# A change to a kernel

A Trainium2 kernel in raw Bass. Each change is traced through the code before it is run; then its result is given, and at the end why.

## The inputs

From the reference program:

~~~python
D_MODEL = 1024
BATCH = 1
SEQ = 256
DEPTH = 2
N_A_LAYERS = DEPTH // 2
N_B_LAYERS = DEPTH - N_A_LAYERS
RMS_EPS = 1e-6
RET_HEADS = D_MODEL // 256
RET_QK_DIM = D_MODEL // RET_HEADS
RET_V_DIM = 2 * D_MODEL // RET_HEADS
RET_IN_WIDTH = 6 * D_MODEL
RET_CHUNK = 128
RET_ROT_BASE = 10000.0
GN_EPS = 1e-6
ATT_HEADS = 16
ATT_HEAD_DIM = D_MODEL // ATT_HEADS
DIL_GROUPS = ((128, 1), (512, 4), (2048, 16))
N_GROUPS = 3
ATT_BLOCK = 128
ROPE_THETA = 500000.0
ROPE_DIMS = ATT_HEAD_DIM // 4
Q_WIDTH = N_GROUPS * ATT_HEADS * ATT_HEAD_DIM
D_FF = 2816
CONV_WIDTH = 3
MEM_LEN = 256
EPS = 1e-6
GLA_HEADS = 4
GLA_DV = 96
GLA_DK = 48
GLA_QK = GLA_HEADS * GLA_DK
GLA_WIDTH = GLA_HEADS * GLA_DV
GLA_GATE_RANK = 16
GLA_TAU = 16.0
GLA_CHUNK = 64
CONV_WIDTH_2 = 256
CONV_K = 3
MLA_HEADS = 6
MLA_NOPE = 64
MLA_ROPE = 32
MLA_V = 64
MLA_Q_RANK = 256
MLA_KV_RANK = 256
MLA_WIDTH = MLA_HEADS * MLA_V
ROPE_BASE = 10000.0
Q_BLOCK = 128
D_MIX = GLA_WIDTH + CONV_WIDTH_2 + MLA_WIDTH
def setup_inputs(seed=0):
    out = dict(first_inputs(seed))
    for name, value in second_inputs(seed + 1).items():
        if name != "x":
            out[name + "_2"] = value
    return out
def setup_inputs(seed=0):
    import zlib
    import numpy as np
    out = dict(_drawn_inputs(seed))
    spreads = {}
    factors = {'kv_norm': 3.264,
     'norm_ffn_post': 2.89,
     'ffn_conv_b': 2.833,
     'norm_mix_2': 4.492,
     'gla_b_gate_2': 44.078,
     'gla_norm_2': 64.0,
     'mla_q_norm_2': 8.0,
     'mla_kv_norm_2': 8.0,
     'norm_xattn_2': 29.041,
     'norm_mem_2': 27.652,
     'norm_final_2': 7.945}
    for name, (base, spread) in spreads.items():
        noise = np.random.default_rng([zlib.crc32(name.encode()), seed]).standard_normal(out[name].shape)
        drawn = base * np.exp(spread * noise) if base else spread * noise
        out[name] = __import__('jax').numpy.asarray(drawn.astype(out[name].dtype))
    for name, factor in factors.items():
        out[name] = (out[name] * factor).astype(out[name].dtype)
    return out
~~~

## The kernel

This version passes the check below. Parts that the changes do not touch are left out, as marked.

~~~python
from contextlib import ExitStack
import numpy as np
import concourse.bass as bass
from concourse import mybir
ALU = mybir.AluOpType
ACT = mybir.ActivationFunctionType
F32 = mybir.dt.float32
F32R = mybir.dt.float32r
I32 = mybir.dt.int32
AX_X = mybir.AxisListType.X
P = 128
SEQ = 256
NT = SEQ // P
# ... lines 14 to 18 left out
ATT_HEADS, ATT_HD, GROUPS = 16, 64, ((128, 1), (512, 4), (2048, 16))
NG = len(GROUPS)
ROPE_DIMS = ATT_HD // 4
PAIRS = ATT_HEADS // 2
PLACES = ((0, 0), (0, 1), (1, 1), (0, 2), (1, 2), (1, 0))
CLASSES = 2 * NT
CLS = SEQ // CLASSES
assert all(d == 1 or d % CLASSES == 0 for w, d in GROUPS)
DIL_W = SEQ + 2 * CLS
V_PLACES = tuple((h, g) for g in range(NG) for h in range(2))
PW = 2 * NG * ATT_HD
ITEMS = 2 * NG
# ... lines 31 to 35 left out
GLA_H, GLA_DK, GLA_DV, GLA_C, GLA_RANK, GLA_TAU = 4, 48, 96, 64, 16, 16.0
# ... lines 37 to 52 left out
CUT = np.cumsum((0,) + SPLITS)
# ... lines 54 to 58 left out
def weight_blocks():
# ... lines 60 to 74 left out
    gw = ATT_HEADS * ATT_HD
    for b in range(PAIRS):
        at = lambda places: np.concatenate([r(ATT_HD) + g * gw + (2 * b + h) * ATT_HD for h, g in places])
        cols = at(PLACES)
# ... lines 79 to 83 left out
    part = lambda *ps: np.concatenate([r(CUT[p], CUT[p + 1]) for p in ps])
    pairs = lambda p, q: np.concatenate([r(P) + CUT[s] + u * P for u in range(2) for s in (p, q)])
    mem = r(MEM_H * MEM_HD)
    for l in range(DEPTH):
        blocks.append(("block", "mem_wk_2", l, mem, r(KD)))
        for cols in (part(9, 10), part(0, 1, 3), part(2)):
# ... lines 90 to 94 left out
        for cols in (part(11, 12), part(4), pairs(5, 7), pairs(6, 8)):
# ... lines 96 to 103 left out
    chunks, starts, at = [], [], 0
# ... lines 105 to 120 left out
def shape_tables():
# ... lines 122 to 133 left out
    place = np.concatenate([keys for halves in classes for keys in halves])
    def mask(g, queries, keys):
        window, dil = GROUPS[g]
        dist = queries[:, None] - keys[None, :]
        return np.where((dist >= 0) & (dist % dil == 0) & (dist <= window), f(0), f(NEG)).astype(f)
    masks = []
    for qt in range(NT):
        masks.append(mask(0, place[qt * P:(qt + 1) * P], place))
        masks.append(np.concatenate([np.concatenate([mask(g, own, own) for g in ((1, 2), (2, 1))[c]], axis=1)
                                     for c, own in enumerate(classes[qt])], axis=0))
# ... lines 144 to 149 left out
    causal = [np.where((tok[:, None] + qt * P) >= np.arange((qt + 1) * P)[None, :], f(0), f(NEG)).astype(f) for qt in range(NT)]
    same = (tok[:, None] // GLA_C) == (tok[None, :] // GLA_C)
    upto = (same & (tok[:, None] <= tok[None, :])).astype(f)
    after = (same & (tok[:, None] > tok[None, :])).astype(f)
# ... lines 154 to 156 left out
def hybrid_stack(nc, x_in, wstream, cols_d, rows_in, gate_in, mem_in, pos_in, ident_d, ret_in, dil_in, sec_in, out):
# ... lines 158 to 161 left out
    with ctx:
# ... lines 163 to 202 left out
        bank = ctx.enter_context(nc.psum_tensor("bank", [P, 4, 512], F32))
# ... lines 204 to 230 left out
        d_t = cut(3072, ITEMS, SEQ)
        d_p = [cut(4608 + i * NT * DIL_W, NT * DIL_W) for i in range(2)]
        d_pt = [cut(6912 + i * NT * DIL_W, NT * DIL_W) for i in range(2)]
# ... lines 234 to 236 left out
        d_mask = tables[:, 0:NT * DIL_W]
        dcos = tables[:, NT * DIL_W:NT * DIL_W + DIL_ROPE].rearrange("p (a b) -> p a b", b=ROPE_DIMS)
        dsin = tables[:, NT * DIL_W + DIL_ROPE:NT * DIL_W + 2 * DIL_ROPE].rearrange("p (a b) -> p a b", b=ROPE_DIMS)
# ... lines 240 to 262 left out
        upto, after = tables[:, 384:512], tables[:, 512:640]
# ... lines 264 to 290 left out
        rstd_spread, spread_out = sem("rstd_spread"), sem("spread_out")
        x_half, gv_ready = sem("x_half"), sem("gv_ready")
        row_hi, row_lo = sem("row_hi"), sem("row_lo")
        rstd_step = sem("rstd_step")
        x_ready, post_ready = sem("x_ready"), sem("post_ready")
        dve_step, act_step = sem("dve_step"), sem("act_step")
        rotated = sem("rotated")
        scored, mixed = sem("scored"), sem("mixed")
        masked, z_ready = sem("masked"), sem("z_ready")
        cross_out, conv_done, gelu_done = sem("cross_out"), sem("conv_done"), sem("gelu_done")
        gate_scaled, conv_base = sem("gate_scaled"), sem("conv_base")
        ffn_eps_ready = sem("ffn_eps_ready")
        gv_hi, gv_lo = sem("gv_hi"), sem("gv_lo")
        roped, qk_turned, qk_out = sem("roped"), sem("qk_turned"), sem("qk_out")
        max_ready, exp_done, p_turned = sem("max_ready"), sem("exp_done"), sem("p_turned")
        pt_act, pt_dve = sem("pt_by_act"), sem("pt_by_dve")
        gate_weighed, gate_turned, pair_out = sem("gate_weighed"), sem("gate_turned"), sem("pair_out")
        gated, gated_hi, gated_lo = sem("gated"), sem("gated_hi"), sem("gated_lo")
        p_scaled = sem("p_scaled")
        p_weighed, pair_mixed = sem("p_weighed"), sem("pair_mixed")
        rope_ready, rope_sin, rope_tab = sem("rope_ready"), sem("rope_sin"), sem("rope_tab")
        pool_init = sem("pool_init")
        gla_pe, gla_act, gla_dve = sem("gla_pe"), sem("gla_act"), sem("gla_dve")
        conv_act, conv_pool, conv_hi = sem("conv_act"), sem("conv_pool"), sem("conv_hi")
        mem_turned, mem_hi, mem_lo = sem("mem_turned"), sem("mem_hi"), sem("mem_lo")
        q_half, qh_out = sem("q_half"), sem("qh_out")
        q_hi, q_lo = sem("q_hi"), sem("q_lo")
        o_split = sem("o_split")
        conv_lo, gate_ready = sem("conv_lo"), sem("gate_ready")
        stored = sem("stored")
        gained, scaled = sem("gained"), sem("scaled")
        class Walk:
            def __init__(self):
                self.chunk = self.block = 0
                self.n = {}
                self.by = [{"a": 0, "v": 0}, {"a": 0, "v": 0}]
            def up(self, what, k=1):
                self.n[what] = self.n.get(what, 0) + k
                return self.n[what]
            def at(self, what):
                return self.n.get(what, 0)
            def next_block(self, reader):
                p = self.block % 2
                before = dict(self.by[p])
                self.block += 1
                self.by[p][reader] += 1
                return p, self.by[p][reader], before
        def part_count(c, at):
            return sum(len(ps) - 1 for ps in FIRST_PARTS[:c]) + FIRST_PARTS[c].index(at) + 1
        def mla_at(l):
            return ATT_HEADS + l * (MLA_H + MEM_H)
        def eb_pt(l):
            return ATT_HEADS + (l + 1) * MLA_H + l * MEM_H
        post_scratch = cut(10000, NT, D)
        LAST = ATT_HEADS - 1
        def dil_banks(n):
            b = 2 if n == LAST else 0
            return bank[:, b:b + 2, :].rearrange("p a b -> p (a b)")
        def in_place(rows):
            return rows.rearrange("p (r j) -> p r j", r=CLASSES)
        def by_class(rows):
            return rows.rearrange("p (j r) -> p r j", r=CLASSES)
        def mixed_bank(b):
            return bank[:, 0 if b == PAIRS - 1 else 3, 0:SEQ]
        def mix_bank(h):
            return 0 if h == MEM_H - 1 else 3
        def mix_base(l):
            return RET_HEADS + (l + 1) * MLA_H + l * MEM_H
        block = ctx.enter_context(nc.Block())
        @block.sync
        def _(sp):
            sp.dma_start(ident[:, :], ident_d).then_inc(ident_in, 16)
            for t in range(NT):
                sp.dma_start(x[:, t, :], x_in[t * P:(t + 1) * P, :]).then_inc(x_in_sem[t], 16)
            n = 0
            for c, cuts in enumerate(FIRST_PARTS):
                src = wstream[starts[c]:starts[c] + P * width[c]].rearrange("(p n) -> p n", p=P)
                for a, b in zip(cuts, cuts[1:]):
                    sp.dma_start(raw[:, c, a:b], src[:, a:b]).then_inc(w_landed[c] if b == CW else part_in[n], 16)
                    n += 1
            def load(c, ahead=0, offset=0):
                if c >= RAW:
                    sp.wait_ge(lo_ready, ahead + (c - RAW + 1))
                src = wstream[bass.ds(offset + starts[c], P * width[c])].rearrange("(p n) -> p n", p=P)
                sp.dma_start(raw[:, c % RAW, 0:width[c]], src).then_inc(w_landed[c % RAW], 16)
            for c in range(len(FIRST_PARTS), RAW):
                load(c)
            sp.dma_start(cols[:, DEPTH * KD:], cols_d[:, DEPTH * KD:]).then_inc(cols_in_sem, 16)
            sp.dma_start(tables[:, :], ret_in).then_inc(ret_tables_in, 16)
            sp.dma_start(wgate[:, :], gate_in).then_inc(small_in, 16)
            sp.dma_start(posi[:, :], pos_in).then_inc(small_in, 16)
            c = RAW
            while c < NCH:
                same = next((n for n in range(c, NCH) if width[n] != width[c]), NCH) - c
                rounds = same // RAW if c >= RAW else 0
                if rounds >= 2:
                    with sp.Fori(0, rounds) as i:
                        for m in range(RAW):
                            load(c + m, i * RAW, i * (RAW * P * width[c]))
                    c += rounds * RAW
                else:
                    load(c)
                    c += 1
            for t in range(NT):
                sp.wait_ge(x_ready, NT * 4 + t + 1)
                first = D // 2 if t else 0
                sp.dma_start(out[t * P:(t + 1) * P, first:D], xn[:, t, first:D]).then_inc(stored, 16)
            sp.wait_ge(stored, 16 * (NT + 1))
        @block.gpsimd
        def _(pool):
            w = Walk()
            mem_rows = mem_in.rearrange("(t p) d -> p t d", p=P)
            pool.memset(xn[:, 0, 0:P], 1.0).then_inc(seeded, 1)
            pool.memset(half, -0.5).then_inc(pool_init, 1)
            pool.memset(ones, 1.0).then_inc(pool_init, 1)
            pool.memset(g_lr[0:GLA_RANK + 1, :], 1.0).then_inc(pool_init, 1)
            pool.wait_ge(pool_init, 3)
            def inverse_root(out, n, signal, key):
                pool.wait_ge(rstd_step, w.up("step"))
                pool.tensor_tensor(out, var_eps[:, 0:n], half[:, 0:n], ALU.pow).then_inc(signal, 1)
                pool.wait_ge(signal, w.up(key))
            def rsqrt(done, count, sums, out, scale, signal=rstd_ready, key="rstd", eps=EPS):
                n = sums.shape[1]
# ... lines 414 to 450 left out
            pool.dma_start(tables[:, 0:NT * DIL_W + 2 * DIL_ROPE], dil_in).then_inc(tables_in, 16)
# ... lines 452 to 467 left out
            for h in range(MLA_H):
                scale_gates(1, 2 * ROPE_AT + 3 + h, 2 * ROPE_AT + 4 + h)
                for s in (slice(0, MROPE // 2), slice(MROPE // 2, MROPE)):
# ... lines 471 to 506 left out
        def _(pe):
# ... lines 508 to 519 left out
            def in_order(rows, t):
                return rows[:, t * P:(t + 1) * P]
            def first_tokens(reader, last_turned, tile=in_order):
                p = begin_block(reader)
                wd = len(chunks[w.chunk][2])
                for half in range(2):
# ... lines 526 to 528 left out
                    for step, s in (("high", 0), ("high", 1), ("low", 0), ("high", 2), ("low", 1), ("high", 3), ("low", 2), ("low", 3)):
                        k = 4 * half + s
                        (high_row if step == "high" else low_row)(k)
                        sl = slice(s * wd, (s + 1) * wd)
# ... lines 533 to 543 left out
            def tokens(reader, hi, lo, k0=0, lhs_ready=None, between=(), tile=in_order):
# ... lines 545 to 550 left out
                while k < left:
# ... lines 552 to 554 left out
                    for s in range(len(ks)):
                        if lhs_ready is not None and s % 2 == 0:
                            lhs_ready(k, k + 2)
                        sl = slice(s * wd, (s + 1) * wd)
# ... lines 559 to 567 left out
            def features(reader, hi, lo, k0=0, lhs_ready=None, between=()):
                p = begin_block(reader)
                between = list(between)
                for k in range(0, KD, 4):
# ... lines 572 to 575 left out
                    for s in range(4):
# ... lines 577 to 593 left out
                        for f in range(4):
                            sl = slice(s * 512 + f * P, s * 512 + (f + 1) * P)
# ... lines 596 to 604 left out
            def up_tile(held=None, between=(), merged=True):
# ... lines 606 to 610 left out
                if held is not None:
                    order = [("low", k) for k in range(3)] + [i for k in range(KD - 3) for i in (("high", k), ("low", k + 3))] + [("high", k) for k in range(KD - 3, KD)]
                    for step, k in order:
                        (high_row if step == "low" else low_row)(k)
                        for f in range(2):
                            sl = slice((2 * k + f) * P, (2 * k + f + 1) * P)
# ... lines 617 to 626 left out
                if merged:
                    for k in range(KD):
                        for f in range(2):
                            sl = slice((2 * k + f) * P, (2 * k + f + 1) * P)
                            pe.matmul(pair[:, p, f, SEQ:2 * SEQ], wlo[:, slot, sl], ahi[:, k, :], start=k == 0, stop=False, skip_group_check=True)
                for k in range(KD):
                    both = ahl[:, k, :, :].rearrange("p c s -> p (c s)")
                    for f in range(2):
                        sl = slice((2 * k + f) * P, (2 * k + f + 1) * P)
# ... lines 636 to 644 left out
            def to_model(hi, lo, tiles, first, last, into=None, between=(), tile_ready=None, second_free=None):
# ... lines 646 to 656 left out
                for i, (s, nb, t) in enumerate(todo):
# ... lines 658 to 663 left out
                    sl = slice(s * D + nb * 512, s * D + (nb + 1) * 512)
                    tk = slice(t * P, (t + 1) * P)
# ... lines 666 to 770 left out
            def spread_phases():
# ... lines 772 to 774 left out
                for t in range(NT):
                    for c in range(2):
                        for part in range(NT):
                            rows = slice(c * CLS + part * CLS // NT, c * CLS + (part + 1) * CLS // NT)
                            mm = pe.matmul(bank[rows, 0, t:t + 1], of_class[:, :, 2 * t + c], x_rstd[:, part:part + 1], start=True, stop=True,
                                           tile_position=(0, rows.start))
# ... lines 781 to 815 left out
                features("v", ahi, alo, lhs_ready=ready, between=() if h else [nothing, nothing, nothing, spread_rows])
                if h:
                    ret_scores(h - 1)
                tokens("a", ahi, alo)
                p = (w.block - 1) % 2
                r_vpair[h] = (p, w.by[p]["a"])
                if h:
                    ret_mix(h - 1)
                tokens("a", ahi, alo)
                if h:
                    ret_turn(h - 1)
            second_free = []
            into = summed_in_pairs(second_free)
            base = w.at("turn") - 2 * (RET_HEADS - 1)
            last = RET_HEADS - 1
            follow = {0: lambda: ret_scores(last), 1: lambda: ret_mix(last), 3: lambda: ret_turn(last)}
            for i in range(RET_KT // 2):
                pe.wait_ge(turned_lo, base + i + 1)
                to_model(bhi, blo, (2 * i, 2 * i + 1), i == 0, i == RET_KT // 2 - 1, into, second_free=None if i else second_free)
                follow.get(i, nothing)()
            def ffn(l):
                held = []
                turn_rows(added, (4, 9, 0), held=held)
                base = w.at("gv")
                for j in range(UPS + 1):
                    if j < UPS:
                        up_tile(held[0] if j == 0 else None)
                        up_tile(between=() if j else [nothing, nothing, spread_rows], merged=j < UPS - 1)
                    if l and j == MEM_AT:
                        mem_turn(0, 0)
                    if j:
                        i = j - 1
                        to_model(bhi, blo, (2 * (i % 4), 2 * (i % 4) + 1), i == 0, i == UPS - 1,
                                 tile_ready=lambda s: pe.wait_ge(gv_lo, base + 2 * i + s + 1))
                    if l and j == MEM_AT:
                        mem_turn(0, 1)
                w.up("gv", FF_TILES)
            ffn(0)
            def dil_turn(b):
                pe.wait_ge(roped, 4 * (b + 1))
                if b:
                    pe.wait_ge(pt_act, 2 * b)
                    pe.wait_ge(pt_dve, 2 * b)
                for r in range(3):
                    for i in range(2):
                        src, tile = (d_k, 2 * r + i) if 2 * r + i < 3 else (d_q, 2 * r + i - 3)
                        for t in range(NT):
                            mm = pe.transpose(bank[:, r, (i * NT + t) * P:(i * NT + t + 1) * P],
                                              src[:, t, tile * P:(tile + 1) * P], ident[:, :])
                    mm.then_inc(qk_turned, 1)
            def dil_scores(b, h):
                n = 2 * b + h
                flat = dil_banks(n)
                if h == 0:
                    pe.wait_ge(qk_out, 3 * (b + 1))
                elif n < LAST:
                    pe.wait_ge(pt_act, n)
                    pe.wait_ge(pt_dve, n)
# ... lines 874 to 891 stand in the diff
                pe.wait_ge(p_weighed, 2 * (n + 1))
                for qt in range(NT):
                    for s in range(0, DIL_W, P):
                        mm = pe.transpose(dil_banks(n)[:, qt * 512 + s:qt * 512 + s + P], d_p[n % 2][:, qt * DIL_W + s:qt * DIL_W + s + P], ident[:, :])
                mm.then_inc(p_turned, 1)
            def dil_mix(b):
                pe.wait_ge(pt_act, 2 * (b + 1))
                pe.wait_ge(pt_dve, 2 * (b + 1))
                pe.wait_ge(drained_a[d_vpair[b][0]], d_vpair[b][1])
                if b and b < PAIRS - 1:
                    pe.wait_ge(o_split, b)
                v = d_v[b % 2]
                out_t = [mixed_bank(b)[h * ATT_HD:(h + 1) * ATT_HD, :] for h in range(2)]
                pt = [d_pt[h].rearrange("p (q c) -> p q c", q=NT) for h in range(2)]
                for kt in range(NT):
                    for h in range(2):
                        pe.matmul(out_t[h].rearrange("p (q c) -> p q c", q=NT), v[:, kt, h * ATT_HD:(h + 1) * ATT_HD],
                                  pt[h][:, :, kt * P:(kt + 1) * P], start=kt == 0, stop=False, skip_group_check=True)
                for qt in range(NT):
                    for c in range(2):
                        for h in range(2):
                            item = slice(P + c * P + h * ATT_HD, P + c * P + (h + 1) * ATT_HD)
                            own = slice(qt * P + c * CLS, qt * P + (c + 1) * CLS)
                            mm = pe.matmul(out_t[h][:, own], v[:, qt, item], pt[h][:, qt, SEQ + c * CLS:SEQ + (c + 1) * CLS], start=False,
                                           stop=(qt, c) == (NT - 1, 1), skip_group_check=True)
                mm.then_inc(pair_mixed, 1)
            aside = next_pair()
            keep_warm(aside, 18)
            pe.wait_ge(post_ready, 2 + 4)
            held = []
            turn_rows(added, (0, 2, 0), aside, held)
            d_vpair = {}
            for b in range(PAIRS):
                at = {i: nothing for i in range(12)}
                if b == 0:
                    at[5] = spread_phases
                if b:
                    c = b - 1
                    at[2] = lambda c=c: dil_turn(c)
                    at[4] = lambda c=c: dil_scores(c, 0)
                    at[7] = lambda c=c: dil_pturn(c, 0)
                    at[9] = lambda c=c: dil_scores(c, 1)
                if b >= 2:
                    at[0] = lambda c=b - 2: dil_pturn(c, 1)
                    at[2] = lambda c=b - 2: (dil_mix(c), dil_turn(c + 1))
                steps = [at[i] for i in range(12)]
                if b == 0:
                    first_tokens("a", held[0])
                else:
                    tokens("a", bhi, blo, between=steps[0:4])
                tokens("a", bhi, blo, between=steps[4:8])
                p = (w.block - 1) % 2
                d_vpair[b] = (p, w.by[p]["a"])
                if b == 0:
                    pe.wait_ge(q_lo, KD)
                tokens("a", ahi, alo, between=steps[8:12])
            c = PAIRS - 1
            second_free = []
# ... lines 950 to 956 left out
            def dil_out(i, t, nb, ending=None):
                slot = (w.chunk + i // 2) % RING
                sl = slice(i % 2 * D + nb * 512, i % 2 * D + (nb + 1) * 512)
                k, tk = KD + 4 + i, slice(t * P, (t + 1) * P)
# ... lines 961 to 990 left out
            for l in range(DEPTH):
# ... lines 992 to 1022 left out
                def half_of(h):
                    return slice(h % 2 * GLA_HALF, h % 2 * GLA_HALF + GLA_DK)
                def gla_sums():
# ... lines 1026 to 1029 left out
                    for h in range(GLA_H):
                        for i, c in enumerate((1, 2)):
                            rows = slice((c % 2) * GLA_C, (c % 2 + 1) * GLA_C)
                            mm = pe.matmul(bank[half_of(h), 3 - i, h // 2:h // 2 + 1], g_la[rows, c // 2, h * GLA_DK:(h + 1) * GLA_DK],
                                           ones[rows, :], start=True, stop=True)
# ... lines 1035 to 1045 left out
                def gla_scores():
                    pe.wait_ge(gla_act, ga + 6)
                    pe.wait_ge(gla_dve, gd + 6)
                    for pr in range(GLA_PAIRS):
                        for t in range(NT):
                            for j in range(2):
                                i, tk = pr * NT + t, slice(t * P, (t + 1) * P)
# ... lines 1053 to 1055 left out
                def gla_states():
                    pe.wait_ge(*gv_done)
                    for c, h in [(c, 2 * pr + j) for pr in range(GLA_PAIRS) for j in range(2) for c in (0, 1)] + [(2, h) for h in range(GLA_H)]:
                        if (c, h) == (2, 0):
                            pe.wait_ge(gla_dve, gd + 8)
                        rows = slice((c % 2) * GLA_C, (c % 2 + 1) * GLA_C)
                        mm = pe.matmul(bank[half_of(h), (2, 3, 1)[c], h // 2 * GLA_DV:(h // 2 + 1) * GLA_DV],
                                       g_E3[rows, c // 2, h * GLA_DK:(h + 1) * GLA_DK],
                                       m_gv[rows, c // 2, h * GLA_DV:(h + 1) * GLA_DV], start=True, stop=True)
# ... lines 1065 to 1106 left out
                def mla_mix(h):
# ... lines 1108 to 1114 left out
                    for kt in range(NT):
                        for j in range(2):
                            vs = slice((2 * a + j) * MV, (2 * a + j + 1) * MV)
                            queries = slice(at + kt * P, at + SEQ)
# ... lines 1119 to 1197 left out
                for half in range(2):
                    for i in range(2):
                        c = w.chunk + i
                        pe.wait_ge(lo_ready, c + 1)
                        for s in range(4):
# ... lines 1203 to 1205 left out
                            for f in range(2):
                                sl = slice(s * 512 + (2 * half + f) * P, s * 512 + (2 * half + f + 1) * P)
# ... lines 1208 to 1253 left out
        def _(act):
# ... lines 1255 to 1275 left out
            def used(k):
                for _ in range(k):
                    split_hi(w.chunk)
                    w.chunk += 1
                act.wait_ge(chunk_used, w.chunk)
            def passed():
                w.chunk += 1
                act.wait_ge(chunk_used, w.chunk)
            def catch_up():
                split_hi(w.chunk - 1)
# ... lines 1286 to 1305 left out
            def turn_out(dst, tiles, gain, src=None, each=False, classes=False):
                g = w.up("turn") - 1
                act.wait_ge(turned, g + 1)
                for i, k in enumerate(tiles):
                    for hi, gcol in zip(dst, gain):
                        o, rows = hi[0][:, hi[1] + k, :], src[:, i * SEQ:(i + 1) * SEQ]
                        if classes:
                            o, rows = in_place(o), by_class(rows)
                        mm = act.activation(o, rows, ACT.Copy, scale=1.0 if gcol is None else cols[:, gcol + k:gcol + k + 1])
# ... lines 1315 to 1442 left out
                        gv_high(i)
                    if i == FF_TILES - 1:
                        used(1)
                    if l and i == 2 * MEM_AT + 1:
                        passed()
                        mem_out(0, 1)
                        catch_up()
                post_squares()
            ffn(0)
            w.up("x_rstd", NT)
            rows_out([(bhi, 0)], [COLS["kv_norm"]], True, True)
            catch_up()
            for k in range(KD):
                if k % 2 == 0:
                    act.wait_ge(turned_lo, w.at("turn") - KD // 2 + k // 2 + 1)
                ins = act.activation(in_place(ahi[:, k, :]), by_class(bank[:, k // 2, (k % 2) * SEQ:(k % 2 + 1) * SEQ]), ACT.Copy,
                               scale=cols[:, COLS["norm_mix_pre"] + KD + k:COLS["norm_mix_pre"] + KD + k + 1])
                if k % 2:
                    ins.then_inc(q_hi, 1)
            row_squares(added)
            def qk_copy(b):
                for r in range(3):
                    act.wait_ge(qk_turned, 3 * b + r + 1)
                    act.activation(d_t[:, 2 * r:2 * r + 2, :], bank[:, r, :], ACT.Copy).then_inc(qk_out, 1)
            def dil_exp(b, h):
                n = 2 * b + h
                act.wait_ge(max_ready, n + 1)
                shift, total = (last_nmx, last_den) if n == LAST else (nmx, den)
                for qt, sl in enumerate((slice(0, DIL_W), slice(DIL_W, 2 * DIL_W))):
                    act.activation(d_p[n % 2][:, sl], d_p[n % 2][:, sl], ACT.Exp, bias=shift[:, qt:qt + 1],
                                   scale=ATT_HD ** -0.5, accum_out=total[:, qt:qt + 1]).then_inc(exp_done, 1)
            def dil_pt(b, h):
                n = 2 * b + h
                act.wait_ge(p_turned, n + 1)
                act.activation(d_pt[n % 2][:, 0:DIL_W], dil_banks(n)[:, 0:DIL_W], ACT.Copy).then_inc(pt_act, 1)
            def read_values(v):
                p, n, _ = w.next_block("a")
                low, high = slice(0, CLS), slice(CLS, P)
                for t in range(NT):
                    act.activation(v[low, t, 0:2 * P], pair[low, p, t, 0:2 * P], ACT.Copy, scale=ph_rstd[low, t:t + 1]).then_inc(act_step, 1)
                    act.activation(v[high, t, :].rearrange("p (a d) -> p a d", a=3)[:, 0:3:2, :],
                                   pair[high, p, t, 0:2 * P].rearrange("p (a d) -> p a d", a=2), ACT.Copy,
                                   scale=ph_rstd[high, t:t + 1]).then_inc(act_step, 1)
                    act.activation(v[high, t, P:2 * P], pair[low, p, t, 2 * P:3 * P], ACT.Copy, scale=ph_rstd[low, t:t + 1]).then_inc(act_step, 1)
                    ins = act.activation(v[low, t, 2 * P:3 * P], pair[high, p, t, 2 * P:3 * P], ACT.Copy, scale=ph_rstd[high, t:t + 1])
                    ins.then_inc(drained_a[p] if t == NT - 1 else act_step, 1)
            for b in range(PAIRS):
                c = b - 1
                if b >= 2:
                    dil_pt(b - 2, 1)
                used(1)
                if b:
                    qk_copy(c)
                used(1)
                if b == 0:
                    used(1)
                    act.wait_ge(rstd_spread, w.up("spread"))
                    act.activation(ph_rstd, bank[:, 0, 0:NT], ACT.Copy).then_inc(spread_out, 1)
                    act.wait_ge(spread_out, w.at("spread"))
# ... lines 1502 to 1513 stand in the diff
                passed()
                read_block(d_q, PW, scale=ph_rstd)
                catch_up()
            c = PAIRS - 1
            dil_pt(c - 1, 1)
            qk_copy(c)
            used(1)
            dil_exp(c, 0)
            dil_exp(c, 1)
            used(1)
            dil_pt(c, 0)
            w.chunk += 1
            dil_pt(c, 1)
            post_squares(in_pairs=True)
            w.up("x_rstd", NT)
            ffn(1)
            w.up("x_rstd", NT)
            def summed(t):
                if t == 1:
                    w.chunk += 1
                p, n, _ = w.next_block("v")
                act.wait_ge(drained_v[p], n)
            for l in range(DEPTH):
                row_squares(added if l == 0 else summed)
                catch_up()
                passed()
                catch_up()
                rows_out([(ahi, 0)], [COLS["norm_mix_2"] + l * KD])
                passed()
                p, n, _ = w.next_block("a")
                act.activation(e_kT.rearrange("p (a b) m -> p a (b m)", a=2), pair[:, p, :, :], ACT.Copy).then_inc(drained_a[p], 1)
                catch_up()
                used(1)
                act.wait_ge(rope_tab, 4 * MLA_H)
                spread_row(squared=True)
                passed()
                x_scale_ready()
                p, n, _ = w.next_block("v")
                for s in range(2):
                    for t in range(NT):
                        i = s * NT + t
                        sl = slice(s * RANK, (s + 1) * RANK)
                        act.activation(m_cn[:, t, sl], pair[:, p, t, sl], ACT.Square, scale=x_rstd[:, t:t + 1], accum_out=sq_sum[:, i:i + 1]).then_inc(ssq_ready, 1)
                catch_up()
                used(1)
                passed()
                read_block(m_gqk, 400, scale=x_rstd)
                turn_out([(bhi, 0)], (0, 1), [COLS["mla_q_norm_2"] + l * 2], bank[:, 0, :])
                turn_out([(bhi, 5)], (0, 1), [COLS["mla_kv_norm_2"] + l * 2], bank[:, 1, :])
                catch_up()
                passed()
                act.wait_ge(gla_pe, 7 * l + 1)
                act.activation(g_lr[0:GLA_RANK, :], bank[0:GLA_RANK, 2, 0:SEQ], ACT.Copy).then_inc(gla_act, 1)
                catch_up()
                act.activation(warm_exp, ones, ACT.Exp).then_inc(act_step, 1)
                passed()
                read_block(m_gv, GV, scale=x_rstd)
                catch_up()
# ... lines 1572 to 1599 left out
                both = slice(0, GLA_HALF + GLA_DK)
# ... lines 1601 to 1617 left out
                def mla(g):
# ... lines 1619 to 1625 left out
                    if 0 <= g - 1 < MLA_H:
                        h = g - 1
                        act.wait_ge(max_ready, mla_at(l) + h + 1)
                        for qt, sl in enumerate((slice(0, P), slice(P, 384))):
                            act.activation(m_p[h % 2][:, sl], m_p[h % 2][:, sl], ACT.Exp, bias=nmx[:, qt:qt + 1],
                                           scale=MQK ** -0.5, accum_out=den[:, qt:qt + 1]).then_inc(exp_done, 1)
# ... lines 1632 to 1748 left out
        def _(dve):
# ... lines 1750 to 1758 left out
            def used(k):
                for _ in range(k):
                    split_lo(w.chunk)
                    w.chunk += 1
                dve.wait_ge(chunk_used, w.chunk)
            def passed():
                w.chunk += 1
                dve.wait_ge(chunk_used, w.chunk)
            def catch_up():
                split_lo(w.chunk - 1)
# ... lines 1769 to 1789 left out
            def add_post(in_pairs=False):
# ... lines 1791 to 1822 left out
                for i in range(4):
                    if i == 2:
                        dve.wait_ge(*done[1])
                    sl = slice(i * D // 4, (i + 1) * D // 4)
# ... lines 1827 to 1951 left out
            def rope_angles():
# ... lines 1953 to 1964 left out
                for part in (c1, c2, c3):
                    step(dve.scalar_tensor_tensor(ang, turns, -part, ang, ALU.mult, ALU.add))
# ... lines 1967 to 1995 left out
                            dve.wait_ge(spread_out, w.up("spread"))
                            dve.wait_ge(drained_v[p], n)
                        step(dve.tensor_tensor(gate, pair[:, p, 0, 0:SEQ] if i else ug, rstd_row[:, :], ALU.mult))
                        step(dve.tensor_scalar(cv, gate, cols[:, at + 2:at + 3], cols[:, at + 3:at + 4], ALU.mult, ALU.add))
                    step(dve.scalar_tensor_tensor(cv[:, 1:SEQ], gate[:, 0:SEQ - 1], cols[:, at + 1:at + 2], cv[:, 1:SEQ], ALU.mult, ALU.add))
                    dve.scalar_tensor_tensor(cv[:, 2:SEQ], gate[:, 0:SEQ - 2], cols[:, at:at + 1], cv[:, 2:SEQ], ALU.mult, ALU.add).then_inc(conv_done, 1)
                    if i:
                        gv_low(i - 1)
                    if i == FF_TILES - 1:
                        dve.wait_ge(gelu_done, w.up("ff"))
                        dve.tensor_tensor(gv, gl, pair[:, p, 1, 0:SEQ], ALU.mult).then_inc(drained_v[p], 1)
                    if l and i == 7:
                        rope_angles()
                        dve.wait_ge(mem_rstd_ready, 1)
                        mem_scale(0)
                    if l and i == 2 * MEM_AT + 1:
                        mem_out(0, 0)
                        catch_up()
                    if i == FF_TILES - 1:
                        gv_low(i)
                    if l and i == 2 * MEM_AT + 1:
                        passed()
                        mem_out(0, 1)
                        catch_up()
                    elif i % 2 and i > 1:
                        used(1)
                add_post()
            ffn(0)
            w.up("spread")
            rows_out([(bhi, blo, 0)], [COLS["kv_norm"]], True, True)
            catch_up()
            for k in range(KD):
                dve.wait_ge(q_hi, k // 2 + 1)
                low_half(alo[:, k, :], bank[:, k // 2, (k % 2) * SEQ:(k % 2 + 1) * SEQ], ahi[:, k, :],
                         COLS["norm_mix_pre"] + KD + k, True).then_inc(q_lo, 1)
            def rope(buf, p, n):
                v = buf.rearrange("p t (i d) -> p (t i) d", d=ATT_HD)
                dve.wait_ge(drained_a[p], n)
                dve.tensor_tensor(d_rc, v[:, :, 0:ROPE_DIMS], dcos, ALU.mult).then_inc(dve_step, 1)
                dve.tensor_tensor(d_rs, v[:, :, 0:ROPE_DIMS], dsin, ALU.mult).then_inc(dve_step, 1)
                dve.wait_ge(dve_step, w.up("step", 2))
                h = ROPE_DIMS // 2
                dve.tensor_tensor(v[:, :, 0:h], d_rc[:, :, 0:h], d_rs[:, :, h:2 * h], ALU.subtract).then_inc(roped, 1)
                dve.tensor_tensor(v[:, :, h:2 * h], d_rc[:, :, h:2 * h], d_rs[:, :, 0:h], ALU.add).then_inc(roped, 1)
            top, top_neg = mx, nmx
            def softmax_max(src, mask, dst, parts, scale, n, prior, own=None):
                mx, nmx = own or (top, top_neg)
                dve.wait_ge(scored, RET_HEADS + n + 1)
                if n and own is None:
                    dve.wait_ge(exp_done, 2 * n)
                if prior:
                    dve.wait_ge(p_turned, prior)
                for more, qt, s, m in parts:
                    if more and qt == 0:
                        dve.wait_ge(dve_step, w.at("step"))
                    dve.tensor_tensor_reduce(dst[:, m], src[:, s], mask[:, m], 1.0, mx[:, qt:qt + 1] if more else -3.0e38,
                                             ALU.add, ALU.max, mx[:, qt:qt + 1]).then_inc(dve_step, 1)
                    w.up("step")
                dve.wait_ge(dve_step, w.at("step"))
                dve.tensor_scalar(nmx, mx, -scale, None, ALU.mult).then_inc(max_ready, 1)
            def dil_max(b, h):
                n = 2 * b + h
                softmax_max(dil_banks(n), d_mask, d_p[n % 2], ((False, 0, slice(0, DIL_W), slice(0, DIL_W)), (False, 1, slice(512, 512 + DIL_W), slice(DIL_W, 2 * DIL_W))),
                            ATT_HD ** -0.5, n, n - 1 if n >= 2 else 0, (last_mx, last_nmx) if n == LAST else None)
            def dil_pt(b, h):
                n = 2 * b + h
                dve.wait_ge(p_turned, n + 1)
                if n >= 2:
                    dve.wait_ge(pair_mixed, b)
                dve.tensor_copy(d_pt[n % 2][:, DIL_W:2 * DIL_W], dil_banks(n)[:, 512:512 + DIL_W]).then_inc(pt_dve, 1)
            def dil_weigh(b, h):
                n = 2 * b + h
                dve.wait_ge(exp_done, 2 * (n + 1))
                if n:
                    dve.wait_ge(p_weighed, 2 * n)
                step(dve.reciprocal(rden, last_den if n == LAST else den))
                for t in range(NT):
                    sl = slice(t * DIL_W, (t + 1) * DIL_W)
                    dve.tensor_scalar(d_p[n % 2][:, sl], d_p[n % 2][:, sl], rden[:, t:t + 1], None, ALU.mult).then_inc(p_weighed, 1)
            dve.wait_ge(tables_in, 16)
            def dil_osplit(b):
                dve.wait_ge(pair_mixed, b + 1)
                src = in_place(mixed_bank(b))
                dve.tensor_copy(by_class(bhi[:, KD + b, :]), src).then_inc(dve_step, 1)
                dve.wait_ge(dve_step, w.up("step"))
                dve.tensor_tensor(by_class(blo[:, KD + b, :]), src, by_class(bhi[:, KD + b, :].bitcast(F32)), ALU.subtract).then_inc(o_split, 1)
            for b in range(PAIRS):
                c = b - 1
                if b >= 2:
                    dil_pt(b - 2, 1)
                used(1)
                used(1)
                p, n, _ = w.next_block("a")
                if b:
                    dil_max(c, 0)
                rope(d_k, p, n)
                if b:
                    dil_weigh(c, 0)
                used(1)
                if b >= 2:
                    dil_osplit(b - 2)
                used(1)
                w.next_block("a")
                if b:
                    dil_pt(c, 0)
                passed()
                if b:
                    dil_max(c, 1)
                catch_up()
                passed()
                p, n, _ = w.next_block("a")
                if b:
                    dil_weigh(c, 1)
                rope(d_q, p, n)
                catch_up()
            c = PAIRS - 1
            dil_pt(c - 1, 1)
            dil_osplit(c - 1)
            used(1)
            dil_max(c, 0)
            dil_max(c, 1)
            dil_weigh(c, 0)
            dil_weigh(c, 1)
            w.chunk += 2
            dil_pt(c, 0)
            dil_pt(c, 1)
# ... lines 2122 to 2125 left out
            for l in range(DEPTH):
# ... lines 2127 to 2139 left out
                for s in range(2):
                    for t in range(NT):
                        i = s * NT + t
                        sl = slice(s * RANK, (s + 1) * RANK)
# ... lines 2144 to 2202 left out
                K = slice(0, GLA_HALF + GLA_DK)
# ... lines 2204 to 2225 left out
                for c, bk in ((1, 3), (2, 1)):
                    for pr in range(GLA_PAIRS):
                        hs = slice(pr * GLA_DV, (pr + 1) * GLA_DV)
# ... lines 2229 to 2253 left out
                def mla(g):
                    if 0 <= g - 2 < MLA_H:
# ... lines 2256 to 2260 left out
                        for t in range(NT):
                            sl = slice(h * MV, (h + 1) * MV)
# ... lines 2263 to 2265 left out
                    if 0 <= g - 1 < MLA_H:
                        h = g - 1
                        softmax_max(bank[:, 1, :], causal, m_p[h % 2], ((False, 0, slice(0, P), slice(0, P)), (False, 1, slice(P, 384), slice(P, 384))),
# ... lines 2269 to 2382 left out
            first, second = slice(0, D // 2), slice(D // 2, D)
# ... lines 2384 to 2390 left out
def kernel(**inputs):
# ... lines 2392 to 2396 left out
    for (name, layer, cs, ks), at in zip(chunks, starts):
# ... lines 2398 to 2409 left out
    rows = np.stack([post[0], ffp[0], post[1], ffp[1], a["norm_final_2"]])
    gate = np.concatenate([a["gla_w_gate_2"], a["gla_b_gate_2"][:, None, :]], axis=1).transpose(1, 0, 2).reshape(GLA_RANK + 1, -1)
    ident, ret, dil, sec = shape_tables()
    arrays = {"x_d": a["x"][0], "wstream_d": stream, "cols_d": cols, "rows_d": rows, "gate_d": gate, "mem_d": a["mem_2"][0],
# ... lines 2414 to 2421 left out
~~~

## The check

Each version is built for the chip and then run in the instruction-level simulator with its race detector on. The run must end, and the outputs must be finite and agree with the reference within bounds. A version can fail by a data race, a semaphore race, a deadlock, NaN or inf, wrong values, a read of memory that it has not written, or a refusal by the build. The simulator fills memory that was never written with NaN and refuses most reads of bytes that still belong to an earlier tile.

## Change 1, to the kernel above

~~~diff
--- before.py
+++ after.py
@@ -874,18 +874,16 @@
                 else:
                     pe.wait_ge(o_split, b)
                 for qt in range(NT):
-                    i = PLACES.index((h, 0))
-                    rows = slice((i % 2) * ATT_HD, (i % 2 + 1) * ATT_HD)
-                    pe.matmul(flat[:, qt * 512:qt * 512 + SEQ], d_t[rows, 3 + i // 2, qt * P:(qt + 1) * P], d_t[rows, i // 2, :],
-                              start=True, stop=True)
-                    for side in range(2):
+                    for part in range(3):
                         for c in range(2):
-                            i = PLACES.index((h, ((1, 2), (2, 1))[c][side]))
+                            g = 0 if part == 0 else ((1, 2), (2, 1))[c][part - 1]
+                            i = PLACES.index((h, g))
                             rows = slice((i % 2) * ATT_HD, (i % 2 + 1) * ATT_HD)
                             own = slice(qt * P + c * CLS, qt * P + (c + 1) * CLS)
-                            at = qt * 512 + SEQ + side * CLS
-                            mm = pe.matmul(flat[c * CLS:(c + 1) * CLS, at:at + CLS], d_t[rows, 3 + i // 2, own], d_t[rows, i // 2, own],
-                                           start=True, stop=True)
+                            keys = slice(0, SEQ) if g == 0 else own
+                            at = qt * 512 + (0, SEQ, SEQ + CLS)[part]
+                            mm = pe.matmul(flat[c * CLS:(c + 1) * CLS, at:at + keys.stop - keys.start], d_t[rows, 3 + i // 2, own],
+                                           d_t[rows, i // 2, keys], start=True, stop=True)
                 mm.then_inc(scored, 1)
             def dil_pturn(b, h):
                 n = 2 * b + h
@@ -1502,12 +1500,15 @@
                 read_block(d_k, PW, scale=ph_rstd)
                 if b:
                     dil_exp(c, 0)
-                used(2 if b else 1)
+                if b:
+                    used(1)
+                passed()
+                if b:
+                    dil_pt(c, 0)
+                catch_up()
                 if b >= 2:
                     act.wait_ge(pair_mixed, b - 1)
                 read_values(d_v[b % 2])
-                if b:
-                    dil_pt(c, 0)
                 used(1)
                 if b:
                     dil_exp(c, 1)
~~~

### Trace

1. The diff by hunk.
- Hunk 1 (PE, `dil_scores`): the 128-row group-0 score matmul becomes two 64-row matmuls, c = 0, 1, inside one `part` loop. It touches `flat` (banks 0-1, or 2-3 for n = LAST = 15), `d_t`, `PLACES` indices and `scored`.
- Hunk 2 (ACT, `b` loop): `used(2 if b else 1)` becomes `used(1)` (b > 0), `passed()`, `dil_pt(c, 0)`, `catch_up()`. `dil_pt(c, 0)` moves ahead of `act.wait_ge(pair_mixed, b - 1)` and `read_values`. It touches `d_pt[0]`, bank 0, `p_turned`, `pt_act`, `chunk_used`, `split_hi`.

2. Hunk 1, values. NT = 2, CLASSES = 4, CLS = 64, DIL_W = 384. For part 0, g = 0, `keys = slice(0, 256)`, `at = qt*512`, width 256. `own` is qt*128 + 0:64 for c = 0 and qt*128 + 64:128 for c = 1. Output partitions `c*64:(c+1)*64` get the same queries that the old matmul gave them. For parts 1 and 2, `[c][part - 1]` is the old `[c][side]`, `at` is 256 or 320, width 64. The products are the same as before.

3. Accumulation bits. Every matmul has `start=True, stop=True`, so each overwrites its own elements. The Trainium skill's page "PSUM — Partial Sum Buffer" says that `first_mm` clears bits and leaves data. Columns 0:256, 256:320 and 320:384 lie inside one 512-column bank, so nothing earlier is lost.

4. Row tiles. `d_t[rows, ...]` has K = 64 and starts at partition 0 or 64 by `i % 2`. PLACES gives (0,0)→0, (0,1)→1, (1,1)→2, (0,2)→3, (1,2)→4, (1,0)→5.
- h = 0: g0 rows 0:64, g1 rows 64:128, g2 rows 64:128.
- h = 1: g0 rows 64:128, g1 rows 0:64, g2 rows 0:64.
So part 0 uses one row tile and parts 1 and 2 use the other, in the same bank.

5. Sequence for h = 0, qt = 0, bank 0, new code:
- M1: row tile 0, out partitions 0:64, columns 0:256.
- M2: row tile 0, partitions 64:128, columns 0:256.
- M3: row tile 64, partitions 0:64, columns 256:320.
- M4: row tile 64, partitions 64:128, columns 256:320.
- M5, M6: row tile 64, columns 320:384.
All six are 64×64 tiles. No wait stands between them; the only signal is `mm.then_inc(scored, 1)` on the last matmul of the call, that of qt = 1.

6. Can two row tiles write one bank × quadrant at once? The Trainium skill's page "PSUM — Partial Sum Buffer" states that different row tiles must not access one bank at the same time, that software has to synchronise them, and that two writes from different row tiles of one tiling mode into one bank × quadrant collide. The page "TensorE: Matmul & The Clock Gate" states that matmuls on distinct tiles run concurrently, starting about 4 ns apart, in program order. M1 streams 256 columns into quadrants 0-1 of bank 0. M2 sits on another column tile and overlaps it. M3 sits on tile (64, 0), distinct from both, and writes quadrants 0-1 of bank 0. M2 and M4 form the same pair on quadrants 2-3. Program order fixes start and end order but does not keep them from overlapping.

7. Why did the old code escape? The old group-0 matmul had M = 128, a 64×128 tile, while the following ones were 64×64. The tiling modes differed, so the pair fell outside the condition that step 6 cites. The change puts the group-0 matmuls into the same mode as groups 1 and 2. The suspicion stands: same mode, different row tile, same bank and quadrant, no semaphore. It arises at b = 1, `dil_scores(0, 0)`, on its first call. For h = 1 the roles swap (row tile 64, then 0). At n = 15 it repeats in banks 2-3. Across qt, M6 of qt 0 and M1 of qt 1 differ in row tile but write banks 0 and 1, which is clean.

8. Hunk 2, chunk count. At b = 0 the old `used(1)` advanced one chunk; the new `passed()` advances one and `catch_up()` calls `split_hi(w.chunk - 1)`, with the number of that same chunk. At b > 0 the old code advanced two; the new one does `used(1)` plus `passed()`, also two, with both `split_hi` calls in order. Later `chunk_used` targets are unchanged.

9. Can the delayed split deadlock? `passed()` waits `chunk_used` for a chunk before the `split_hi` call with its number is issued. PE must consume that chunk without that `split_hi` call. The bodies of `tokens` and `split_hi` are left out, so this is not decided here. The printed ACT loop uses `passed(); read_block(d_q...); catch_up()` on `tokens` blocks, and the DVE loop does so too, which is consistent but not proof.

10. `dil_pt(c, 0)` waits `p_turned >= 2c + 1`. On PE, `dil_pturn(c, 0)` is `at[7]`, within the second block, and needs `p_weighed >= 2(n + 1)`. DVE issues `dil_weigh(c, 0)` before its third `used(1)`, needing `exp_done` from `dil_exp(c, 0)`, which ACT issued earlier. Whether `at[7]` needs the split that now follows `dil_pt` depends on the omitted `tokens` lines. `pt_act` still counts one increment per head, in order n = 0, 1, 2, ….

11. Does the moved write to `d_pt[0][:, 0:384]` race with the read in `dil_mix(c - 1)`? At b = 2, ACT writes for n = 2 before `act.wait_ge(pair_mixed, 1)`. PE runs `dil_mix(0)` at `at[2]`, followed by `dil_turn(1)`, which increments `qk_turned`. ACT's `qk_copy(1)` waits `qk_turned >= 4` earlier in the same trip. Matmuls complete in program order, as step 6's TensorE page states, and `p_turned >= 3` comes from a still later transpose. The reads are finished; this closes on `act.wait_ge(p_turned, n + 1)`. At b = 7 it is `p_turned >= 13` after `dil_mix(5)`; at b = 1 no mix precedes.

12. Bank 0 reuse. `dil_scores(c, 1)` waits `pt_act >= n`, which now arrives earlier but still after the copy completes. `read_values` keeps its `pair_mixed` wait for `d_v`. ACT reads bank 0 while DVE reads bank 1 at columns 512:896, so they stay apart.

13. Weighing. The products and counts hold, and the ACT move is covered by `p_turned`. A deadlock through the delayed split is possible only on unseen lines. The fault that the printed lines show is in steps 5 to 7: unordered TensorE writes from two row tiles of one tiling mode into one bank × quadrant, present on every schedule from the first `dil_scores` call. The forecast is a PSUM bank conflict, reported as a data race.

Verdict before the run: it fails with a data race (chance of passing: 30 in 100).

### Result

The version failed with a data race.

~~~text
PsumBankConflict: PSUM bank conflict (core 0): PE WRITE(bank) and the earlier PE WRITE(bank) both use PSUM bank 4, partitions 0-31, and nothing orders them: the earlier instruction is PE instruction #2334 and engine PE is only synchronized with PE instructions through #2309. PSUM collision: two Tensor Engine matmuls from different row tiles (stationary operands at SBUF partitions 0 and 64, tiling mode 64x64) write the same PSUM bank quadrant (partitions 0-63 and 0-63) without ordering. The PE array runs different row tiles of one tiling mode concurrently; on trn2 this is NRT error 1004 (PSUM_COLLISION) at 4 or more fp32 columns per matmul and silently wrong sums at 1-2 columns.
Prior Instruction I-3274 :  PE Matmult wait:S[qk_out]>=3 out=[dt.float32@bank_set:[[2048, 64], [1, 256]]] in=[dt.float32@arena_set+3072:[[13344, 64], [1, 256]], dt.float32@arena_set+3840:[[13344, 64], [1, 64]]] start_tensor_calc=True stop_tensor_calc=True tile_size=(64, 64) tile_position=(0, 0) 
Current Instruction I-3276 :  PE Matmult out=[dt.float32@bank_set+256:[[2048, 64], [1, 64]]] in=[dt.float32@arena_set+857088:[[13344, 64], [1, 64]], dt.float32@arena_set+857856:[[13344, 64], [1, 64]]] start_tensor_calc=True stop_tensor_calc=True tile_size=(64, 64) tile_position=(64, 0) 
~~~

## Trying a fix

Steps 5 to 7 found it: I-3274, tile_position=(0, 0), is M1 of `dil_scores(0, 0)`; I-3276, tile_position=(64, 0), is M3, in the same bank and quadrants. A repair must make PE wait for both part 0 matmuls before parts 1 and 2; one wait for both `qt` banks suffices.

~~~diff
--- before.py
+++ after.py
@@ -297,4 +297,5 @@
         rotated = sem("rotated")
         scored, mixed = sem("scored"), sem("mixed")
+        near_scored = sem("near_scored")
         masked, z_ready = sem("masked"), sem("z_ready")
         cross_out, conv_done, gelu_done = sem("cross_out"), sem("conv_done"), sem("gelu_done")
@@ -874,6 +875,6 @@
                 else:
                     pe.wait_ge(o_split, b)
-                for qt in range(NT):
-                    for part in range(3):
+                for part in range(3):
+                    for qt in range(NT):
                         for c in range(2):
                             g = 0 if part == 0 else ((1, 2), (2, 1))[c][part - 1]
@@ -885,4 +886,7 @@
                             mm = pe.matmul(flat[c * CLS:(c + 1) * CLS, at:at + keys.stop - keys.start], d_t[rows, 3 + i // 2, own],
                                            d_t[rows, i // 2, keys], start=True, stop=True)
+                    if part == 0:
+                        mm.then_inc(near_scored, 1)
+                        pe.wait_ge(near_scored, n + 1)
                 mm.then_inc(scored, 1)
             def dil_pturn(b, h):
~~~

All four group 0 matmuls finish before a matmul of the other row tile starts; matmuls complete in program order, so the increment on the last covers them. Parts 1 and 2 share one row tile, and the next head is held back by its own waits or, at n = 15, writes other banks. The new count is `n + 1`, right if heads run in order 0 to 15. One more semaphore is needed. The main risk is hunk 2, whose delayed `split_hi` rests on left-out lines. Chance of passing: 83 in 100.

The patched version passed the check.

The run confirms that the added wait removes the conflict and that `n + 1` counts right; no chip ran it. It is a cure. A wait is not the only possible repair, though the try says that one must be added: separate banks for the two row tiles would also keep them apart. PE gives up the overlap of group 0 with groups 1 and 2, and one wait for both `qt` orders slightly more than needed: parts 1 and 2 of `qt` 0 also wait for part 0 of `qt` 1. Hunk 2 stayed and passed along, though no run tested it alone.

## Why change 1 failed

The rule that decides the case is on the Trainium skill's page "PSUM — Partial Sum Buffer": two row tiles of one tiling mode must not write one bank × quadrant unordered, even at disjoint columns. Before the change, the group-0 matmul had 128 output rows, so its tiling mode differed from that of groups 1 and 2. A chip would be harmed (not run): that page records error 1004 at four or more fp32 columns per matmul, and these write 256 and 64.

The trace in hindsight. Steps 4 to 7 decided it, and they hold. The wait for `qk_out` at 3 in the message confirms `dil_scores(0, 0)`, the first call, which is made in the loop trip b = 1.

Steps 9 and 10 rested on the left-out `tokens` and `split_hi`. The patched version keeps the ACT reordering unchanged, and the simulator reports no deadlock and no race on `d_pt`. That settles those doubts there and agrees with step 11.

To carry over. When a change alters a matmul's row count, start partitions, output place or order on PE, list tile size, stationary start partition, bank and quadrant for it and its unsynchronised neighbours on PE. Matmuls of one tiling mode from different row tiles need separate banks or quadrants, or a wait or an explicit drain between them, even when their columns are disjoint.
